# A change to a kernel

A Trainium2 kernel in Tile. Each change is traced through the code before it is run; then its result is given, and at the end why.

## The reference

~~~python
import numpy as np
def setup_inputs():
    N, E, D = 512, 65536, 1024
    return {
        "features": np.random.randn(N, D).astype(np.float32),
        "src": np.random.randint(0, N, size=(E,)).astype(np.int64),
        "dst": np.random.randint(0, N, size=(E,)).astype(np.int64),
        "w": np.random.randn(D, D).astype(np.float32),
    }
def reference(features, src, dst, w):
    N, D = features.shape
    src_feat = features[src]
    msg = src_feat @ w
    out = np.zeros((N, D), dtype=np.float32)
    np.add.at(out, dst, msg)
    return out.astype(np.float32)
import numpy as _np_drawn
_drawn = setup_inputs
def setup_inputs():
    _np_drawn.random.seed(125018694)
    return _drawn()
~~~

## The kernel

This version passes the check below.

~~~python
from contextlib import ExitStack
import concourse.bass as bass
import concourse.tile as tile
from concourse import bass_utils, mybir
from concourse._compat import with_exitstack
FP = mybir.dt.float32
FPH = mybir.dt.float16
BF = mybir.dt.bfloat16
I32 = mybir.dt.int32
I16 = mybir.dt.int16
U8 = mybir.dt.uint8
F8 = mybir.dt.float8e5
ALU = mybir.AluOpType
ACTF = mybir.ActivationFunctionType
P = 128
N_NODES = 512
D = 1024
E = 65536
NCOLS = E // P
XCOLS = NCOLS + 2
CHUNKS = [64, 96, 112, 112, 80, 50]
CMAX = max(CHUNKS)
LANES = 8
WORD_BITS = (0x1F3 << 9) | 0x0FF
@with_exitstack
def kernel_body(
    ctx: ExitStack,
    tc: tile.TileContext,
    features: bass.AP,
    src: bass.AP,
    dst: bass.AP,
    w: bass.AP,
    out: bass.AP,
):
    nc = tc.nc
    N, Dm = features.shape
    E_ = src.shape[0]
    assert (N, Dm, E_) == (N_NODES, D, E), (N, Dm, E_)
    NS = N // P
    ND = Dm // P
    assert sum(CHUNKS) == XCOLS
    sb = ctx.enter_context(tc.tile_pool(name="mp_sb", bufs=1))
    psum = ctx.enter_context(tc.tile_pool(name="mp_psum", bufs=7, space=bass.MemoryType.PSUM))
    psum1 = ctx.enter_context(tc.tile_pool(name="mp_psum1", bufs=1, space=bass.MemoryType.PSUM))
    ring_ctx = tc.tile_pool(name="mp_ring", bufs=2)
    ring = ring_ctx.__enter__()
    ctx.enter_context(tc.manual_schedule())
    vec, act, pe, pool = nc.vector, nc.scalar, nc.tensor, nc.gpsimd
    src_raw = sb.tile([P, XCOLS, 2], I32, name="src_raw")
    dst_raw = sb.tile([P, XCOLS, 2], I32, name="dst_raw")
    src_v = src.rearrange("(p j) -> p j", p=P).bitcast(I32).rearrange("p (j t) -> p j t", t=2)
    dst_v = dst.rearrange("(p j) -> p j", p=P).bitcast(I32).rearrange("p (j t) -> p j t", t=2)
    c0 = CHUNKS[0]
    nc.sync.dma_start(src_raw[:, 0:c0, :], src_v[:, 0:c0, :])
    nc.sync.dma_start(dst_raw[:, 0:c0, :], dst_v[:, 0:c0, :])
    nc.sync.dma_start(src_raw[:, c0:NCOLS, :], src_v[:, c0:, :])
    nc.sync.dma_start(dst_raw[:, c0:NCOLS, :], dst_v[:, c0:, :])
    ident = sb.tile([P, P], FPH, name="ident")
    pool.memset(ident[:], 1.0)
    pool.affine_select(ident[:], ident[:], pattern=[[-1, P]], compare_op=ALU.is_equal,
                       fill=0.0, base=0, channel_multiplier=1)
    gate = sb.tile([P, 1], I32, name="gate")
    pool.tensor_copy(gate[:], dst_raw[:, 0:1, 0])
    f_sb = sb.tile([P, NS, D], FPH, name="f_sb")
    f_v = features.rearrange("(a i j) d -> i a j d", a=32, i=NS, j=4)
    for i in range(NS):
        pool.dma_start(f_sb[:, i, :], f_v[i])
    w_sb = sb.tile([P, ND, D], FPH, name="w_sb")
    w_v = w.rearrange("(m p) d -> p m d", p=P)
    for h in range(2):
        pool.dma_start(w_sb[:, :, h * 512:(h + 1) * 512], w_v[:, :, h * 512:(h + 1) * 512])
    ones = sb.tile([P, XCOLS], I32, name="ones")
    vec.memset(ones[:], 1)
    vec.memset(src_raw[:, NCOLS:XCOLS, :], -1)
    vec.memset(dst_raw[:, NCOLS:XCOLS, :], 0)
    u_t = sb.tile([P, XCOLS], I32, name="u_t")
    sh_t = sb.tile([P, XCOLS], I32, name="sh_t")
    e_t = sb.tile([P, XCOLS], I32, name="e_t")
    v_t = sb.tile([P, XCOLS], I32, name="v_t")
    vs_t = sb.tile([P, XCOLS], I32, name="vs_t")
    vd_t = sb.tile([P, XCOLS], I32, name="vd_t")
    wi_t = sb.tile([P, XCOLS], I32, name="wi_t")
    dl_t = sb.tile([P, XCOLS], I32, name="dl_t")
    kx_t = sb.tile([P, XCOLS, 4], I32, name="kx_t")
    lx_t = sb.tile([P, XCOLS, 4], I32, name="lx_t")
    pack_t = sb.tile([P, NCOLS], I32, name="pack_t")
    pair_t = sb.tile([P, NCOLS // 2], I32, name="pair_t")
    m_t = sb.tile([P, NCOLS // 2], I32, name="m_t")
    def codes(a, b):
        s, d = src_raw[:, a:b, 0], dst_raw[:, a:b, 0]
        vec.tensor_scalar(u_t[:, a:b], d, 4, 16, op0=ALU.logical_shift_right, op1=ALU.bitwise_and)
        vec.scalar_tensor_tensor(u_t[:, a:b], s, 12, u_t[:, a:b],
                                 op0=ALU.bitwise_and, op1=ALU.bitwise_or)
        act.activation(v_t[:, a:b], u_t[:, a:b], ACTF.Copy, bias=36.0, scale=3.0)
        vec.tensor_scalar(sh_t[:, a:b], s, 3, 3, op0=ALU.bitwise_and, op1=ALU.logical_shift_left)
        vec.tensor_scalar(e_t[:, a:b], d, 31, None, op0=ALU.bitwise_and)
    def values(a, b):
        vec.tensor_tensor(vd_t[:, a:b], ones[:, a:b], e_t[:, a:b], op=ALU.logical_shift_left)
        vec.tensor_tensor(vs_t[:, a:b], v_t[:, a:b], sh_t[:, a:b], op=ALU.logical_shift_left)
    def find_pairs(a, b):
        vec.scalar_tensor_tensor(pack_t[:, a:b], src_raw[:, a:b, 0], 9, dst_raw[:, a:b, 0],
                                 op0=ALU.logical_shift_left, op1=ALU.bitwise_or)
        act.activation(m_t[:, a // 2:b // 2], pack_t[:, a + 1:b:2], ACTF.Copy, bias=262144.0)
        pr = pair_t[:, a // 2:b // 2]
        vec.tensor_tensor(pr, pack_t[:, a:b:2], pack_t[:, a + 1:b:2], op=ALU.bitwise_xor)
        vec.tensor_scalar(pr, pr, WORD_BITS, None, op0=ALU.bitwise_and)
    def part_pairs(a, b):
        odd = vs_t[:, a + 1:b:2]
        vec.scalar_tensor_tensor(odd, pair_t[:, a // 2:b // 2], 0, odd,
                                 op0=ALU.not_equal, op1=ALU.mult)
    def take_out():
        mf = sb.tile([P, 1], FP, name="mf")
        mi = sb.tile([P, 1], I32, name="mi")
        vec.scalar_tensor_tensor(m_t[:], pair_t[:], 0, m_t[:], op0=ALU.is_equal, op1=ALU.mult,
                                 accum_out=mf[:])
        vec.tensor_copy(mi[:], mf[:])
        vec.tensor_scalar(src_raw[:, NCOLS:NCOLS + 1, 0], mi[:], 9, 512,
                          op0=ALU.logical_shift_right, op1=ALU.bitwise_xor)
        vec.tensor_scalar(dst_raw[:, NCOLS:NCOLS + 1, 0], mi[:], 511, None,
                          op0=ALU.bitwise_and)
    def lanes(a, b):
        d8 = dst_raw[:, a:b, :].bitcast(U8)[:, :, 0]
        for to, key, x, k in ((lx_t, dl_t, d8, 5), (kx_t, wi_t, src_raw[:, a:b, 0], 4)):
            act.activation(key[:, a:b], x, ACTF.Copy, bias=-(0.5 - 0.5 ** (k + 1)), scale=0.5 ** k)
            for l in range(0, LANES, 2):
                act.activation(to[:, a:b, l // 2], key[:, a:b], ACTF.Copy,
                               bias=-float(l + 65536 * (l + 1)), scale=65537.0)
    cpack_ps = psum1.tile([P, 256], FP, name="cpack_ps", padded_shape=[P, 512])
    def onehots(a, n):
        b = a + n
        so = ring.tile([P, CMAX, 32], I32, name="so", tag="so")
        xo = ring.tile([P, CMAX, LANES], I32, name="xo", tag="xo")
        do = ring.tile([P, CMAX, 64], I32, name="do", tag="do")
        vec.scalar_tensor_tensor(
            xo[:, :n, :], lx_t[:, a:b].bitcast(I16), 0,
            vd_t[:, a:b].unsqueeze(2).broadcast_to([P, n, LANES]),
            op0=ALU.is_equal, op1=ALU.mult)
        kx = kx_t[:, a:b].bitcast(I16)
        vsb = vs_t[:, a:b].unsqueeze(2).broadcast_to([P, n, LANES])
        for p in range(32 // LANES):
            vec.scalar_tensor_tensor(
                so[:, :n, p * LANES:(p + 1) * LANES], kx, p * LANES, vsb,
                op0=ALU.is_equal, op1=ALU.mult)
        for k in range(8):
            o = do[:, :n, k * LANES:(k + 1) * LANES]
            if k <= 6:
                vec.tensor_scalar(o, xo[:, :n, :], 6 - k, 0x40404040,
                                  op0=ALU.logical_shift_left, op1=ALU.bitwise_and)
            else:
                vec.tensor_scalar(o, xo[:, :n, :], 1, 0x40404040,
                                  op0=ALU.logical_shift_right, op1=ALU.bitwise_and)
        return so, do
    def count(a, n, so, do):
        for c in range(0, n, 2):
            pe.matmul(
                cpack_ps[:],
                so[:, c:c + 2, :].bitcast(F8),
                do[:, c:c + 2, :].bitcast(F8),
                start=(a + c == 0),
                stop=(a + c == XCOLS - 2),
                perf_mode=mybir.MatmulPerfMode.DoubleRow,
                skip_group_check=True,
            )
    ft_sb = sb.tile([P, ND, NS, P], FPH, name="ft_sb")
    fw_sb = sb.tile([P, NS, D], FPH, name="fw_sb")
    def transposes():
        for m2 in range(0, ND, 2):
            t_ps = psum.tile([P, 2, NS, P], FPH, name="t_ps", tag="ps")
            for m in range(2):
                for i in range(NS):
                    pe.transpose(t_ps[:, m, i, :], f_sb[:, i, (m2 + m) * P:(m2 + m + 1) * P],
                                 ident[:])
            act.copy(ft_sb[:, m2:m2 + 2], t_ps[:])
    def project(g):
        h, i = divmod(g, NS)
        p_ps = psum.tile([P, 512], FP, name="p_ps", tag="ps")
        for m in range(ND):
            pe.matmul(p_ps[:], ft_sb[:, m, i, :], w_sb[:, m, h * 512:(h + 1) * 512],
                      start=(m == 0), stop=(m == ND - 1))
        act.copy(fw_sb[:, i, h * 512:(h + 1) * 512], p_ps[:])
    projects = {0: [0, 1, 2, 3], 1: [4, 5], 2: [6, 7]}
    a = 0
    for t, n in enumerate(CHUNKS):
        if t == 0:
            codes(0, c0)
            lanes(0, c0)
            find_pairs(0, c0)
            values(0, c0)
            part_pairs(0, c0)
        so, do = onehots(a, n)
        if t == 0:
            lanes(c0, c0 + CHUNKS[1])
            find_pairs(c0, NCOLS)
            take_out()
            codes(c0, XCOLS)
            values(c0, XCOLS)
            part_pairs(c0, NCOLS)
        count(a, n, so, do)
        if t == 0:
            transposes()
            lanes(c0 + CHUNKS[1], sum(CHUNKS[:3]))
            lanes(sum(CHUNKS[:3]), XCOLS)
        for g in projects.get(t, []):
            project(g)
        a += n
    idle_ps = psum.tile([P, 512], FP, name="idle_ps", tag="ps")
    for _ in range(8):
        pe.matmul(idle_ps[:], ident[:], f_sb[:, 0, 0:512], start=True, stop=True)
    ring_ctx.__exit__(None, None, None)
    late = ctx.enter_context(tc.tile_pool(name="mp_late", bufs=1))
    cp_i = late.tile([P, 2, P], I32, name="cp_i")
    fld = late.tile([P, 4, NS, P], I32, name="fld")
    ct_sb = late.tile([P, 4, NS, P], FPH, name="ct_sb")
    accs = late.tile([P, 8], FP, name="accs")
    cp_v = cpack_ps.rearrange("p (b h lj) -> p h b lj", b=8, h=2)
    quarters = [(0, 0), (1, 0), (0, 1), (1, 1)]
    for q, (jd, lh) in enumerate(quarters):
        if jd == 0:
            vec.tensor_scalar(cp_i[:, lh].rearrange("p (b lj) -> p b lj", b=8), cp_v[:, lh],
                              32.0, None, op0=ALU.mult)
        for i in range(NS):
            vec.tensor_scalar(fld[:, q, i, :].rearrange("p (lj b) -> p lj b", b=8),
                              cp_i[:, lh].rearrange("p (b lj) -> p lj b", b=8),
                              3 * (i + 4 * jd), 7,
                              op0=ALU.logical_shift_right, op1=ALU.bitwise_and)
        act.activation(ct_sb[:, q], fld[:, q], ACTF.Copy, accum_out=accs[:, q:q + 1])
    mx_i = late.tile([P, 1], I32, name="mx_i")
    s1 = late.tile([P, 1], FP, name="s1")
    one_f = late.tile([P, 1], FP, name="one_f")
    lost = late.tile([1, 1], I32, name="lost")
    vec.memset(one_f[:], 1.0)
    vec.tensor_reduce(mx_i[:], cp_i[:], axis=mybir.AxisListType.XY, op=ALU.max)
    vec.tensor_scalar(accs[:, 4:5], mx_i[:], float(1 << 24), -4194304.0,
                      op0=ALU.is_ge, op1=ALU.mult)
    for q, (jd, lh) in enumerate(quarters):
        r = 256 * jd + P * lh
        out_sb = late.tile([P, D], FP, name=f"out_sb{q}")
        for h in range(2):
            o_ps = psum.tile([P, 512], FP, name="o_ps", tag="ps")
            for i in range(NS):
                pe.matmul(o_ps[:], ct_sb[:, q, i, :], fw_sb[:, i, h * 512:(h + 1) * 512],
                          start=(i == 0), stop=(i == NS - 1))
            o = out_sb[:, h * 512:(h + 1) * 512]
            if h == 0:
                act.copy(o, o_ps[:])
            else:
                vec.tensor_copy(o, o_ps[:])
            nc.sync.dma_start(out[r:r + P, h * 512:(h + 1) * 512], o)
        if q == 0:
            vec.tensor_reduce(s1[:], accs[:, 0:5], axis=mybir.AxisListType.X, op=ALU.add)
        if q == 1:
            sum_ps = psum.tile([1, 1], FP, name="sum_ps", tag="ps", padded_shape=[P, 512])
            pe.matmul(sum_ps[:], s1[:], one_f[:], start=True, stop=True)
            vec.tensor_scalar(lost[:], sum_ps[:], float(E), None, op0=ALU.not_equal)
    flag = nc.values_load(lost[0:1, 0:1], min_val=0, max_val=1)
    with tc.If(flag > 0):
        general_path(tc, psum, features, w, out, src_raw, dst_raw)
def general_path(tc, psum, features, w, out, src_raw, dst_raw):
    nc = tc.nc
    vec, pe = nc.vector, nc.tensor
    NS, ND = N_NODES // P, D // P
    with tc.tile_pool(name="gp_sb", bufs=1) as gp:
        f32 = gp.tile([P, NS, D], FP, name="gp_f")
        nc.gpsimd.dma_start(f32[:], features.rearrange("(i p) d -> p i d", p=P))
        w32 = gp.tile([P, ND, D], FP, name="gp_w")
        nc.gpsimd.dma_start(w32[:], w.rearrange("(m p) d -> p m d", p=P))
        iota = gp.tile([P, N_NODES], FP, name="gp_iota")
        row = gp.tile([P, 1], FP, name="gp_row")
        vec.memset(iota[:], 1.0)
        vec.memset(row[:], -1.0)
        vec.tensor_tensor_scan(iota[:], iota[:], iota[:], row[:], op0=ALU.mult, op1=ALU.add)
        ks = gp.tile([P, NCOLS], FP, name="gp_ks")
        kd = gp.tile([P, NCOLS], FP, name="gp_kd")
        vec.tensor_copy(ks[:], src_raw[:, 0:NCOLS, 0])
        vec.tensor_copy(kd[:], dst_raw[:, 0:NCOLS, 0])
        zero = gp.tile([P, N_NODES], BF, name="gp_zero")
        vec.memset(zero[:], 0.0)
        c_ps = [psum.tile([P, N_NODES], FP, name=f"gp_c{i}", tag="ps") for i in range(NS)]
        for i in range(NS):
            pe.matmul(c_ps[i][:], zero[:, 0:P], zero[:], start=True, stop=False,
                      skip_group_check=True)
        so = gp.tile([P, N_NODES], BF, name="gp_so")
        do = gp.tile([P, N_NODES], BF, name="gp_do")
        with tc.For_i(0, NCOLS, 1) as c:
            vec.tensor_scalar(so[:], iota[:], ks[:, bass.ds(c, 1)], None, op0=ALU.is_equal)
            vec.tensor_scalar(do[:], iota[:], kd[:, bass.ds(c, 1)], None, op0=ALU.is_equal)
            for i in range(NS):
                pe.matmul(c_ps[i][:], so[:, i * P:(i + 1) * P], do[:], start=False, stop=False,
                          skip_group_check=True)
        for i in range(NS):
            pe.matmul(c_ps[i][:], zero[:, 0:P], zero[:], start=False, stop=True,
                      skip_group_check=True)
        c32 = gp.tile([P, NS, N_NODES], FP, name="gp_c32")
        for i in range(NS):
            vec.tensor_copy(c32[:, i, :], c_ps[i][:])
        at32 = gp.tile([P, ND, N_NODES], FP, name="gp_at")
        for m in range(ND):
            a_ps = psum.tile([P, N_NODES], FP, name="gp_aps", tag="ps")
            for i in range(NS):
                pe.matmul(a_ps[:], f32[:, i, m * P:(m + 1) * P], c32[:, i, :],
                          start=(i == 0), stop=(i == NS - 1))
            vec.tensor_copy(at32[:, m, :], a_ps[:])
        for q in range(NS):
            for h in range(2):
                o_ps = psum.tile([P, 512], FP, name="gp_ops", tag="ps")
                for m in range(ND):
                    pe.matmul(o_ps[:], at32[:, m, q * P:(q + 1) * P],
                              w32[:, m, h * 512:(h + 1) * 512],
                              start=(m == 0), stop=(m == ND - 1))
                o_sb = gp.tile([P, 512], FP, name="gp_o", bufs=2)
                vec.tensor_copy(o_sb[:], o_ps[:])
                nc.gpsimd.dma_start(out[q * P:(q + 1) * P, h * 512:(h + 1) * 512], o_sb[:])
_INS = ['features', 'src', 'dst', 'w']
_OUTS = [((512, 1024), 'float32')]
def kernel(**inputs):
    import numpy as _np
    import concourse.bacc as _bacc
    import concourse.tile as _tile
    from concourse import mybir as _mybir
    from concourse.bass_utils import run_bass_kernel_spmd as _run
    nc = _bacc.Bacc("TRN2", target_bir_lowering=False, num_devices=1)
    arrays, args = {}, []
    for name in _INS:
        a = _np.ascontiguousarray(inputs[name])
        if a.dtype.kind in "iu":
            a = a.astype(_np.int64)
        arrays[f"in_{name}_dram"] = a
        args.append(nc.dram_tensor(f"in_{name}_dram", a.shape, _mybir.dt.from_np(a.dtype), kind="ExternalInput").ap())
    for i, (shape, dtype) in enumerate(_OUTS):
        dt = _mybir.dt.from_np(_np.dtype(dtype))
        args.append(nc.dram_tensor(f"out_{i}_dram", shape, dt, kind="ExternalOutput").ap())
    with _tile.TileContext(nc) as tc:
        kernel_body(tc, *args)
    r = _run(nc, [arrays], core_ids=[0])
    got = tuple(r.results[0][f"out_{i}_dram"] for i in range(len(_OUTS)))
    return got[0]
~~~

## The check

Each version is built for the chip and then run in the instruction-level simulator with its race detector on. The run must end, and the outputs must be finite and agree with the reference within bounds. A version can fail by a data race, a semaphore race, a deadlock, NaN or inf, wrong values, a read of memory that it has not written, or a refusal by the build. The simulator fills memory that was never written with NaN and refuses most reads of bytes that still belong to an earlier tile. Tile gives a tile its slot at its first write; tiles of one tag take their slots in the order in which the code first writes them, while other ready work may be reordered; a deadlock over slots is found when the kernel is built. The race detector takes semaphore waits and drains, with what follows from them, as order. Queue order serves between TensorE's matmuls and transposes, except in the row-tile case below; on another engine it does not order a compute instruction's write after an earlier compute instruction's read, whatever the distance. It also counts as data races, when nothing orders them, two engines on one PSUM bank and 32-partition quadrant, reads included; two matmuls from different row tiles of one tiling mode into one bank and quadrant; and two Pool instructions in which different Q7 cores both read or both write the same 16 partitions, the cores being counted from each operand's start partition. A wait on an engine's compute instruction covers its earlier compute instructions. Most reads of SBUF or PSUM bytes last written under another tensor's name are refused, padding included.

## Change 1, to the kernel above

~~~diff
--- before.py
+++ after.py
@@ -7,6 +7,7 @@
 FPH = mybir.dt.float16
 BF = mybir.dt.bfloat16
 I32 = mybir.dt.int32
+U32 = mybir.dt.uint32
 I16 = mybir.dt.int16
 U8 = mybir.dt.uint8
 F8 = mybir.dt.float8e5
@@ -18,10 +19,11 @@
 E = 65536
 NCOLS = E // P
 XCOLS = NCOLS + 2
-CHUNKS = [64, 96, 112, 112, 80, 50]
+CHUNKS = [64, 64, 112, 112, 104, 58]
+FIRST = 2
 CMAX = max(CHUNKS)
 LANES = 8
-WORD_BITS = (0x1F3 << 9) | 0x0FF
+WORD_BITS = (0x1F3 << 9) | 0x1DF
 @with_exitstack
 def kernel_body(
     ctx: ExitStack,
@@ -50,11 +52,10 @@
     dst_raw = sb.tile([P, XCOLS, 2], I32, name="dst_raw")
     src_v = src.rearrange("(p j) -> p j", p=P).bitcast(I32).rearrange("p (j t) -> p j t", t=2)
     dst_v = dst.rearrange("(p j) -> p j", p=P).bitcast(I32).rearrange("p (j t) -> p j t", t=2)
-    c0 = CHUNKS[0]
-    nc.sync.dma_start(src_raw[:, 0:c0, :], src_v[:, 0:c0, :])
-    nc.sync.dma_start(dst_raw[:, 0:c0, :], dst_v[:, 0:c0, :])
-    nc.sync.dma_start(src_raw[:, c0:NCOLS, :], src_v[:, c0:, :])
-    nc.sync.dma_start(dst_raw[:, c0:NCOLS, :], dst_v[:, c0:, :])
+    starts = [sum(CHUNKS[:t]) for t in range(len(CHUNKS))]
+    ca = starts[FIRST]
+    nc.sync.dma_start(src_raw[:, 0:ca, :], src_v[:, 0:ca, :])
+    nc.sync.dma_start(dst_raw[:, 0:ca, :], dst_v[:, 0:ca, :])
     ident = sb.tile([P, P], FPH, name="ident")
     pool.memset(ident[:], 1.0)
     pool.affine_select(ident[:], ident[:], pattern=[[-1, P]], compare_op=ALU.is_equal,
@@ -67,9 +68,12 @@
         pool.dma_start(f_sb[:, i, :], f_v[i])
     w_sb = sb.tile([P, ND, D], FPH, name="w_sb")
     w_v = w.rearrange("(m p) d -> p m d", p=P)
-    for h in range(2):
-        pool.dma_start(w_sb[:, :, h * 512:(h + 1) * 512], w_v[:, :, h * 512:(h + 1) * 512])
-    ones = sb.tile([P, XCOLS], I32, name="ones")
+    pool.dma_start(w_sb[:, 0:4, 0:512], w_v[:, 0:4, 0:512])
+    pool.dma_start(src_raw[:, ca:NCOLS, :], src_v[:, ca:, :])
+    pool.dma_start(dst_raw[:, ca:NCOLS, :], dst_v[:, ca:, :])
+    pool.dma_start(w_sb[:, 4:8, 0:512], w_v[:, 4:8, 0:512])
+    pool.dma_start(w_sb[:, :, 512:D], w_v[:, :, 512:D])
+    ones = sb.tile([P, ca], I32, name="ones")
     vec.memset(ones[:], 1)
     vec.memset(src_raw[:, NCOLS:XCOLS, :], -1)
     vec.memset(dst_raw[:, NCOLS:XCOLS, :], 0)
@@ -78,24 +82,32 @@
     e_t = sb.tile([P, XCOLS], I32, name="e_t")
     v_t = sb.tile([P, XCOLS], I32, name="v_t")
     vs_t = sb.tile([P, XCOLS], I32, name="vs_t")
-    vd_t = sb.tile([P, XCOLS], I32, name="vd_t")
+    vd_t = sb.tile([P, ca], I32, name="vd_t")
     wi_t = sb.tile([P, XCOLS], I32, name="wi_t")
-    dl_t = sb.tile([P, XCOLS], I32, name="dl_t")
+    dl_t = sb.tile([P, ca], I32, name="dl_t")
     kx_t = sb.tile([P, XCOLS, 4], I32, name="kx_t")
-    lx_t = sb.tile([P, XCOLS, 4], I32, name="lx_t")
+    lx_t = sb.tile([P, ca, 4], I32, name="lx_t")
+    dk_t = sb.tile([P, XCOLS], I32, name="dk_t")
+    z_t = sb.tile([P, CMAX, 4], I32, name="z_t")
+    far_t = sb.tile([P, CMAX, LANES], FP, name="far_t")
+    top = sb.tile([P, 1], FP, name="top")
+    vec.memset(top[:], 158.0 * 8388608.0)
+    bits_t = sb.tile([P, CMAX, LANES], I32, name="bits_t")
     pack_t = sb.tile([P, NCOLS], I32, name="pack_t")
     pair_t = sb.tile([P, NCOLS // 2], I32, name="pair_t")
     m_t = sb.tile([P, NCOLS // 2], I32, name="m_t")
     def codes(a, b):
         s, d = src_raw[:, a:b, 0], dst_raw[:, a:b, 0]
-        vec.tensor_scalar(u_t[:, a:b], d, 4, 16, op0=ALU.logical_shift_right, op1=ALU.bitwise_and)
+        vec.tensor_scalar(u_t[:, a:b], d, 1, 16, op0=ALU.logical_shift_right, op1=ALU.bitwise_and)
         vec.scalar_tensor_tensor(u_t[:, a:b], s, 12, u_t[:, a:b],
                                  op0=ALU.bitwise_and, op1=ALU.bitwise_or)
         act.activation(v_t[:, a:b], u_t[:, a:b], ACTF.Copy, bias=36.0, scale=3.0)
         vec.tensor_scalar(sh_t[:, a:b], s, 3, 3, op0=ALU.bitwise_and, op1=ALU.logical_shift_left)
-        vec.tensor_scalar(e_t[:, a:b], d, 31, None, op0=ALU.bitwise_and)
+        vec.tensor_scalar(e_t[:, a:b], d, 31 if b <= ca else 0x1DF, None, op0=ALU.bitwise_and)
     def values(a, b):
-        vec.tensor_tensor(vd_t[:, a:b], ones[:, a:b], e_t[:, a:b], op=ALU.logical_shift_left)
+        if b <= ca:
+            vec.tensor_tensor(vd_t[:, a:b], ones[:, a:b], e_t[:, a:b],
+                              op=ALU.logical_shift_left)
         vec.tensor_tensor(vs_t[:, a:b], v_t[:, a:b], sh_t[:, a:b], op=ALU.logical_shift_left)
     def find_pairs(a, b):
         vec.scalar_tensor_tensor(pack_t[:, a:b], src_raw[:, a:b, 0], 9, dst_raw[:, a:b, 0],
@@ -118,23 +130,37 @@
                           op0=ALU.logical_shift_right, op1=ALU.bitwise_xor)
         vec.tensor_scalar(dst_raw[:, NCOLS:NCOLS + 1, 0], mi[:], 511, None,
                           op0=ALU.bitwise_and)
-    def lanes(a, b):
-        d8 = dst_raw[:, a:b, :].bitcast(U8)[:, :, 0]
-        for to, key, x, k in ((lx_t, dl_t, d8, 5), (kx_t, wi_t, src_raw[:, a:b, 0], 4)):
-            act.activation(key[:, a:b], x, ACTF.Copy, bias=-(0.5 - 0.5 ** (k + 1)), scale=0.5 ** k)
-            for l in range(0, LANES, 2):
-                act.activation(to[:, a:b, l // 2], key[:, a:b], ACTF.Copy,
-                               bias=-float(l + 65536 * (l + 1)), scale=65537.0)
+    def lanes(to, key, x, k):
+        act.activation(key, x, ACTF.Copy, bias=-(0.5 - 0.5 ** (k + 1)), scale=0.5 ** k)
+        for l in range(0, LANES, 2):
+            act.activation(to[:, :, l // 2], key, ACTF.Copy,
+                           bias=-float(l + 65536 * (l + 1)), scale=65537.0)
+    def s_lanes(a, b):
+        lanes(kx_t[:, a:b], wi_t[:, a:b], src_raw[:, a:b, 0], 4)
+    def d_lanes(a, b):
+        lanes(lx_t[:, a:b], dl_t[:, a:b], dst_raw[:, a:b, 0], 6)
+    def d_far(a, b):
+        act.activation(dk_t[:, a:b], e_t[:, a:b], ACTF.Copy, bias=-240.0)
+        for l in range(0, LANES, 2):
+            act.activation(z_t[:, 0:b - a, l // 2], dk_t[:, a:b], ACTF.Copy, scale=-65537.0,
+                           bias=(64.0 * l + 31 - 240) * 65537 + 65536 * 65)
+        act.activation(far_t[:, 0:b - a], z_t[:, 0:b - a].bitcast(I16), ACTF.Abs)
+    def d_words(n):
+        xo = ring.tile([P, CMAX, LANES], I32, name="xo", tag="xo")
+        act.activation(bits_t[:, :n], far_t[:, :n], ACTF.Relu, scale=-8388608.0, bias=top[:])
+        act.activation(xo[:, :n].bitcast(U32), bits_t[:, :n].bitcast(FP), ACTF.Copy)
+        return xo
     cpack_ps = psum1.tile([P, 256], FP, name="cpack_ps", padded_shape=[P, 512])
-    def onehots(a, n):
+    def onehots(a, n, xo=None):
         b = a + n
         so = ring.tile([P, CMAX, 32], I32, name="so", tag="so")
-        xo = ring.tile([P, CMAX, LANES], I32, name="xo", tag="xo")
         do = ring.tile([P, CMAX, 64], I32, name="do", tag="do")
-        vec.scalar_tensor_tensor(
-            xo[:, :n, :], lx_t[:, a:b].bitcast(I16), 0,
-            vd_t[:, a:b].unsqueeze(2).broadcast_to([P, n, LANES]),
-            op0=ALU.is_equal, op1=ALU.mult)
+        if xo is None:
+            xo = ring.tile([P, CMAX, LANES], I32, name="xo", tag="xo")
+            vec.scalar_tensor_tensor(
+                xo[:, :n, :], lx_t[:, a:b].bitcast(I16), 0,
+                vd_t[:, a:b].unsqueeze(2).broadcast_to([P, n, LANES]),
+                op0=ALU.is_equal, op1=ALU.mult)
         kx = kx_t[:, a:b].bitcast(I16)
         vsb = vs_t[:, a:b].unsqueeze(2).broadcast_to([P, n, LANES])
         for p in range(32 // LANES):
@@ -161,6 +187,10 @@
                 perf_mode=mybir.MatmulPerfMode.DoubleRow,
                 skip_group_check=True,
             )
+    def idle(n):
+        idle_ps = psum.tile([P, P], FP, name="idle_ps", tag="ps", padded_shape=[P, 512])
+        for _ in range(n):
+            pe.matmul(idle_ps[:], ident[:], ident[:], start=True, stop=True)
     ft_sb = sb.tile([P, ND, NS, P], FPH, name="ft_sb")
     fw_sb = sb.tile([P, NS, D], FPH, name="fw_sb")
     def transposes():
@@ -171,41 +201,50 @@
                     pe.transpose(t_ps[:, m, i, :], f_sb[:, i, (m2 + m) * P:(m2 + m + 1) * P],
                                  ident[:])
             act.copy(ft_sb[:, m2:m2 + 2], t_ps[:])
-    def project(g):
-        h, i = divmod(g, NS)
-        p_ps = psum.tile([P, 512], FP, name="p_ps", tag="ps")
+    def project(h, groups):
+        ps = [psum.tile([P, 512], FP, name="p_ps", tag="ps") for _ in groups]
         for m in range(ND):
-            pe.matmul(p_ps[:], ft_sb[:, m, i, :], w_sb[:, m, h * 512:(h + 1) * 512],
-                      start=(m == 0), stop=(m == ND - 1))
-        act.copy(fw_sb[:, i, h * 512:(h + 1) * 512], p_ps[:])
-    projects = {0: [0, 1, 2, 3], 1: [4, 5], 2: [6, 7]}
-    a = 0
-    for t, n in enumerate(CHUNKS):
-        if t == 0:
-            codes(0, c0)
-            lanes(0, c0)
-            find_pairs(0, c0)
-            values(0, c0)
-            part_pairs(0, c0)
-        so, do = onehots(a, n)
-        if t == 0:
-            lanes(c0, c0 + CHUNKS[1])
-            find_pairs(c0, NCOLS)
-            take_out()
-            codes(c0, XCOLS)
-            values(c0, XCOLS)
-            part_pairs(c0, NCOLS)
+            for i, p_ps in zip(groups, ps):
+                pe.matmul(p_ps[:], ft_sb[:, m, i, :], w_sb[:, m, h * 512:(h + 1) * 512],
+                          start=(m == 0), stop=(m == ND - 1))
+        for i, p_ps in zip(groups, ps):
+            act.copy(fw_sb[:, i, h * 512:(h + 1) * 512], p_ps[:])
+    c0 = CHUNKS[0]
+    idle(72)
+    codes(0, ca)
+    s_lanes(0, c0)
+    d_lanes(0, c0)
+    find_pairs(0, ca)
+    values(0, ca)
+    part_pairs(0, ca)
+    s_lanes(c0, ca)
+    d_lanes(c0, ca)
+    transposes()
+    so, do = onehots(0, c0)
+    count(0, c0, so, do)
+    so, do = onehots(c0, ca - c0)
+    b = ca + CHUNKS[2]
+    s_lanes(ca, b)
+    d_far(ca, b)
+    find_pairs(ca, NCOLS)
+    take_out()
+    codes(ca, XCOLS)
+    xo = d_words(b - ca)
+    values(ca, XCOLS)
+    part_pairs(ca, NCOLS)
+    project(0, range(NS))
+    count(c0, ca - c0, so, do)
+    for i in range(NS):
+        project(1, [i])
+    for t in range(FIRST, len(CHUNKS)):
+        a, n = starts[t], CHUNKS[t]
+        so, do = onehots(a, n, xo)
+        if t + 1 < len(CHUNKS):
+            s_lanes(a + n, a + n + CHUNKS[t + 1])
+            d_far(a + n, a + n + CHUNKS[t + 1])
+            xo = d_words(CHUNKS[t + 1])
         count(a, n, so, do)
-        if t == 0:
-            transposes()
-            lanes(c0 + CHUNKS[1], sum(CHUNKS[:3]))
-            lanes(sum(CHUNKS[:3]), XCOLS)
-        for g in projects.get(t, []):
-            project(g)
-        a += n
-    idle_ps = psum.tile([P, 512], FP, name="idle_ps", tag="ps")
-    for _ in range(8):
-        pe.matmul(idle_ps[:], ident[:], f_sb[:, 0, 0:512], start=True, stop=True)
+    idle(32)
     ring_ctx.__exit__(None, None, None)
     late = ctx.enter_context(tc.tile_pool(name="mp_late", bufs=1))
     cp_i = late.tile([P, 2, P], I32, name="cp_i")
@@ -232,8 +271,8 @@
     vec.tensor_reduce(mx_i[:], cp_i[:], axis=mybir.AxisListType.XY, op=ALU.max)
     vec.tensor_scalar(accs[:, 4:5], mx_i[:], float(1 << 24), -4194304.0,
                       op0=ALU.is_ge, op1=ALU.mult)
+    out_v = out.rearrange("(h l j r) d -> h j l r d", h=2, l=4, j=2)
     for q, (jd, lh) in enumerate(quarters):
-        r = 256 * jd + P * lh
         out_sb = late.tile([P, D], FP, name=f"out_sb{q}")
         for h in range(2):
             o_ps = psum.tile([P, 512], FP, name="o_ps", tag="ps")
@@ -245,7 +284,7 @@
                 act.copy(o, o_ps[:])
             else:
                 vec.tensor_copy(o, o_ps[:])
-            nc.sync.dma_start(out[r:r + P, h * 512:(h + 1) * 512], o)
+            nc.sync.dma_start(out_v[lh, jd][:, :, h * 512:(h + 1) * 512], o)
         if q == 0:
             vec.tensor_reduce(s1[:], accs[:, 0:5], axis=mybir.AxisListType.X, op=ALU.add)
         if q == 1:
~~~

### Trace

1. Hunks in order.
- `U32` is added. `CHUNKS` becomes [64, 64, 112, 112, 104, 58], sum 514, `FIRST = 2`, `CMAX` stays 112. `WORD_BITS` masks dst with 0x1DF.
- The sync DMAs load columns 0:`ca` only; `starts` = [0, 64, 128, 240, 352, 456], `ca` = 128.
- Columns 128:512 of `src_raw` and `dst_raw` move to Pool DMAs between three `w_sb` loads. `ones` shrinks to 128 columns.
- `vd_t`, `dl_t`, `lx_t` shrink to `ca`. New tiles: `dk_t`, `z_t`, `far_t`, `top`, `bits_t`.
- `codes` takes dst bit 5 into `u_t`; `e_t` is masked with 31 when `b <= ca`, else 0x1DF. `values` writes `vd_t` only when `b <= ca`.
- `lanes` is split into `s_lanes` and `d_lanes` (k = 6, whole dst word). New ScalarE functions `d_far` and `d_words`.
- `onehots` accepts a ready `xo`, tag "xo".
- `idle(n)` uses a tag "ps" bank.
- `project` holds one "ps" tile per group; the main sequence is rewritten.
- The output goes through `out_v`.

2. Loads. Are all index columns written before use? Sync covers 0:128, `pool.dma_start(src_raw[:, ca:NCOLS, :], ...)` and its dst twin cover 128:512, and the two memsets cover 512:514. `w_sb` is covered by [0:4, 0:512], [4:8, 0:512] and [:, 512:1024], all on Pool, which the fp32 to fp16 cast needs. `gate` reads `dst_raw[:, 0:1, 0]`, inside the sync load.

3. New encoding of dst. `u_t` gets `(d >> 1) & 16`, which is bit 5 at weight 16, so `jd` is dst bit 5. The lane key is `d >> 6`, 0..7, and the bit in the word is `d & 31`. `WORD_BITS` 0x1DF drops exactly bit 5, matching. `d_lanes` rounding: d = 63 gives 63/64 − 0.4921875 = 0.492, rounding to 0; d = 64 gives 0.508, rounding to 1; d = 511 gives 7.49, rounding to 7. The key is the floor.

4. Output map. `cp_v` splits the 256 columns as `(b h lj)`, with b the `do` shift index, lane = 4h + l, and j the byte. `fld` orders a row as (lj, b) = 32·l + 8·byte + bit. So dst = 256·lh + 64·l + 32·jd + r. `"(h l j r) d -> h j l r d"` with h=2, l=4, j=2, r=32 gives row 256h + 64l + 32j + r, and `out_v[lh, jd]` is [4, 32, D]. The indices agree; 128 rows meet 128 partitions.

5. `d_far` arithmetic, given a valid `e_t` = 64L + e. `dk_t` = e_t − 240. `z_t` = 65537·(64l + 31 − e_t) + 65536·65. Call A = 64l + 31 − e_t. The low half is A. For A ≥ 0 the high half is A + 65; for A < 0 the borrow makes it A + 64, the value for lane l+1. Even lane matching: A = 31 − e, in 0..31. Odd lane matching, L = l+1: A = −33 − e < 0, high half 31 − e. A non-matching odd lane with A ≥ 0 has high half ≥ 65. `bits_t` = relu((158 − far)·2^23), so a match gives the float 2^e. The nearest non-match has |far| = 33, giving 2^−2, which converts to 0. Values of far ≥ 158 clamp to 0. The scheme yields `1 << e` in the right lane.

6. Shapes of the shrunken tiles. `values(0, ca)` reads `ones[:, 0:128]` and writes `vd_t[:, 0:128]`. `values(ca, XCOLS)` has b = 514 > 128 and skips them. `d_lanes(0, 64)` and `d_lanes(64, 128)` fill `lx_t`, read by `onehots(0, 64)` and `onehots(64, 64)`, the two calls without `xo`. From t = 2 on `xo` is passed, so neither tile is indexed past 128. `z_t`, `far_t`, `bits_t` take at most 112 columns.

7. Who writes `e_t` before each read? The only writer is the last line of `codes`: `vec.tensor_scalar(e_t[:, a:b], d, 31 if b <= ca else 0x1DF, ...)`. The new reader is the first line of `d_far`: `act.activation(dk_t[:, a:b], e_t[:, a:b], ACTF.Copy, bias=-240.0)`. The sequence runs:
- `codes(0, ca)` writes `e_t[:, 0:128]`.
- `b = ca + CHUNKS[2]` = 240.
- `d_far(ca, b)` reads `e_t[:, 128:240]`.
- `find_pairs(ca, NCOLS)`, `take_out()`.
- `codes(ca, XCOLS)` writes `e_t[:, 128:514]`.

The read of columns 128:240 is traced before their write. Tile derives dependencies from traced order, so the later VectorE write is a write after read and is placed behind the ScalarE read; nothing makes the read wait for it. Does any other line fill those bytes? The memsets ahead of that read touch `ident`, `ones`, `top` and columns 512:514 of the raw tiles, and no DMA targets `e_t`. The slot of `e_t` exists from `codes(0, ca)`, but bytes 512..959 of each partition row are unwritten when `d_far(128, 240)` reads them. This is a read of memory never written, on every schedule.

8. What would follow from it. `dk_t`, `z_t` and `far_t` for 128:240 derive from those bytes, and `xo = d_words(b - ca)` reads `far_t` without recomputing it after `codes(ca, XCOLS)`. Chunk 2, 112 columns of edges, would be counted with garbage dst words. Wrong counts come later than the read itself.

9. Later `d_far` calls. In the loop, t = 2 reads `e_t[:, 240:352]`, t = 3 reads 352:456, t = 4 reads 456:514, and t = 5 makes no call. All follow `codes(ca, XCOLS)`, which itself follows `take_out()` writing column 512. Those reads are covered. `s_lanes(128, 240)` reads only `src_raw`, loaded by the Pool DMA; `s_lanes(456, 514)` follows `take_out`.

10. Ring slots, `bufs=2`. Tag "xo" is first written in order: chunk 0, chunk 1, `d_words` for chunk 2, then chunks 3, 4, 5. The chunk 2 tile needs the slot of chunk 0, whose readers are the `do` shifts in `onehots(0, c0)`, already traced. In the loop, `d_words` for t+1 needs the slot of t−1, last read in `onehots` of t−1. Tags "so" and "do": chunk 2 needs the slot of chunk 0, freed by `count(0, ...)`; chunk 3 needs that of chunk 1, freed by `count(c0, ...)`, which precedes it. No cycle forms.

11. PSUM, tag "ps", seven slots. `idle(72)` takes one, released after its matmuls. `transposes` takes four in turn, each emptied by `act.copy`. `project(0, range(NS))` holds four at once, each its own bank, with `start=(m == 0)` per tile, so interleaved groups do not clear one another's bits. Four is within seven. `count` keeps `start` at a + c = 0 and `stop` at 456 + 56 = 512, and every chunk is even. TensorE order of `count` is chunk 0, 1, 2 onward, so the `start` matmul comes first.

12. Space. New tiles add 2056 + 1792 + 3584 + 3584 + 4 bytes per partition; the shrunken ones give back about 10.8 KB. Net growth is near zero.

13. Weighing. The encoding, output map, slots and banks close. One fault is certain: `d_far(ca, b)` reads `e_t[:, 128:240]` before `codes(ca, XCOLS)` writes it. It is met early, ahead of the chunk 2 counts and any output, so the wrong values of step 8 rank behind it. A build refusal of a new operand, such as the `U32` output or the 4×32-row DMA destination, is possible but no printed line shows one. The forecast is a failure by a read of unwritten memory.

Verdict before the run: it reads memory that it has not written, or goes out of bounds (chance of passing: 3 in 100).

### Result

The version read memory that it had not written, or went out of bounds.

~~~text
RuntimeError: Attempt to read data for sbuf tensor e_t_95 (id: 15) accessed memory that's uninitialized
~~~

## Trying a fix

Step 7 of the trace found this fault: the refused tensor `e_t_95` is the tile `e_t`, whose columns 128:240 `d_far(ca, b)` reads before `codes(ca, XCOLS)` writes them. A repair must put that read after the write and still ahead of `d_words`; moving the call does this without computing anything twice.

~~~diff
--- before.py
+++ after.py
@@ -226,8 +226,8 @@
     b = ca + CHUNKS[2]
     s_lanes(ca, b)
-    d_far(ca, b)
     find_pairs(ca, NCOLS)
     take_out()
     codes(ca, XCOLS)
+    d_far(ca, b)
     xo = d_words(b - ca)
     values(ca, XCOLS)
~~~

`codes(ca, XCOLS)` now fills `e_t[:, 128:514]` before `d_far(ca, b)` reads 128:240, and `d_words` reads `far_t` after that. The later `d_far` calls already follow that write. No tile, slot or byte is added, and `codes` does not use anything of `d_far`, so no cycle arises. What remains is what the early stop hid: the unsigned output at 2^31, the conversions and the reordered output store, all of which agree on paper. Chance of passing: 85 in 100.

The patched version passed the check.

The run confirms that `e_t[:, 128:240]` is written before `d_far(ca, b)` reads it; the patched version was not run on a chip. The patch cures the fault. Another mend, not run, is `codes(ca, b)` before `d_far(ca, b)`, with `codes(b, XCOLS)` after `take_out()`, since only column 512 depends on it.

## Why change 1 failed

The rule comes from the check, applied to the order of the code: in traced order a read must follow the write of its bytes, since Tile draws dependencies from that order, and the check refuses most reads of memory that was never written, this ScalarE read of `e_t` among them. Before the change only `values` read `e_t`, each time after the matching `codes`.

A chip would be harmed too (not run): the code would build the dst words of 112 × 128 edges from leftover SBUF bytes; `lost` compares with `E` only the total count, less a penalty where an entry of `cp_i` reaches 2^24, so the fallback is not assured.

The trace in hindsight. Step 7 decided it, and step 13 ranked it first; both hold.

The result settles the doubts of step 13: the failing version was built and reached the simulator, and the patched version differs only by the moved call, so the `U32` output and the `out_v[lh, jd]` destination are accepted. That pass also agrees, in the simulator only, with steps 3 to 5, including the assumed rounding of float to integer conversion (0.508 to 1, 2^−2 to 0), which no printed line states; it does not prove them, since `general_path` would recompute the output wherever the total missed `E`. The wrong counts of step 8 follow from the same misorder and were never reached in a run; the patched version removes their source.

To carry over. When a change gives a tile a new reader and rewrites the sequence of helper calls, list for each call the column range it reads and find the earlier traced call that writes that range; a tile partly written by `codes(0, ca)` is not written for `ca:b`.
